# A change to a kernel

A Trainium2 kernel in raw Bass. Each change is traced through the code before it is run; then its result is given, and at the end why.

## The inputs

From the reference program:

~~~python
D_MODEL = 1024
BATCH = 1
SEQ = 256
DEPTH = 2
GRID_W = 64
CTX_LEN = 256
HEAD_DIM = 64
N_SLOTS = D_MODEL // HEAD_DIM
CONV_CH = D_MODEL // 2
CONV_W = 3
NA_HEADS = N_SLOTS // 2
NA_ROWS = 8
NA_COLS = 16
SWA_HEADS = N_SLOTS // 2
SWA_KV_HEADS = max(1, SWA_HEADS // 4)
SWA_WINDOW = 128
BLOCK = 128
DIFF_HEADS = N_SLOTS // 4
D_FF = 256 * math.ceil(8 * D_MODEL / 3 / 256)
N_EXPERTS = 8
TOP_K = 2
D_FF_EXPERT = D_FF // 2
ROPE_THETA = 10000.0
EPS = 1e-6
NEG = -1e30
N_EVEN = (DEPTH + 1) // 2
N_ODD = DEPTH // 2
NA_W = NA_HEADS * HEAD_DIM
EV_Q = 3 * CONV_CH + NA_W
EV_KV = 2 * NA_W
EV_OUT = CONV_CH + NA_W
C_Q = SWA_HEADS * HEAD_DIM
C_KV = SWA_KV_HEADS * HEAD_DIM
D_QK = DIFF_HEADS * 2 * HEAD_DIM
D_V = DIFF_HEADS * 2 * HEAD_DIM
OD_Q = C_Q + D_QK
OD_KV = 2 * C_KV + D_QK + D_V
OD_OUT = C_Q + D_V
NORM_EPS = 1e-6
D_FF_2 = 2816
CONV_CH_2 = 1024
CONV_WIDTH = 31
SSM_D_INNER = 1024
SSM_HEAD_DIM = 64
SSM_HEADS = SSM_D_INNER // SSM_HEAD_DIM
SSM_GROUPS = 2
def setup_inputs(seed=0):
    out = dict(first_inputs(seed))
    for name, value in second_inputs(seed + 1).items():
        if name != "x":
            out[name + "_2"] = value
    return out
def setup_inputs(seed=0):
    import zlib
    import numpy as np
    out = dict(_drawn_inputs(seed))
    spreads = {}
    factors = {'ev_q_g': 8.0,
     'ev_k_g': 8.0,
     'ev_rpb': 8.0,
     'od_cq_g': 8.0,
     'od_ck_g': 8.0,
     'od_sink': 8.0,
     'od_dq_g': 6.592,
     'od_dk_g': 3.808,
     'od_lam_q1': 2.892,
     'od_lam_k2': 4.086,
     'od_subln_g': 3.364,
     'conv_dw_b_2': 2.708,
     'conv_ln_b_2': 5.211,
     'ssm_conv_b_2': 3.173}
    for name, (base, spread) in spreads.items():
        noise = np.random.default_rng([zlib.crc32(name.encode()), seed]).standard_normal(out[name].shape)
        drawn = base * np.exp(spread * noise) if base else spread * noise
        out[name] = jnp.asarray(drawn.astype(out[name].dtype))
    for name, factor in factors.items():
        out[name] = (out[name] * factor).astype(out[name].dtype)
    return out
~~~

## The kernel

This version passes the check below. Parts that the changes do not touch are left out, as marked.

~~~python
from contextlib import ExitStack
import concourse.bass as bass
from concourse import mybir
import numpy as np
F32 = mybir.dt.float32
F32R = mybir.dt.float32r
ACT = mybir.ActivationFunctionType
ALU = mybir.AluOpType
AX = mybir.AxisListType
P = 128
TOK = 256
NT = TOK // P
D = 1024
KD = D // P
# ... lines 15 to 51 left out
        self.eng, self.sem, self.plan, self.key, self.n = eng, sem, plan, key, 0
# ... lines 53 to 66 left out
    after = (i[:, None] > i[None, :]) * 1.0
# ... lines 68 to 73 left out
    before = np.broadcast_to((e[None, :] < e[:, None]).reshape(1, -1) * 1.0, (P, EXPERTS * EXPERTS))
# ... lines 75 to 97 left out
def program(nc, a, out, plan):
# ... lines 99 to 102 left out
    def sem(name):
        if name not in sems:
            sems[name] = ctx.enter_context(nc.semaphore(name))
        return sems[name]
# ... lines 107 to 118 left out
    spad = sb("spad", [P, KD, P], F32R)
    kb = sb("kb", [P, 5 * P + 64 + 2 + TOK + 1])
    ident, upto, after = kb[:, 0:P], kb[:, P:2 * P], kb[:, 2 * P:3 * P]
    pick_lat, pick_ctx = kb[:, 3 * P:4 * P], kb[:, 4 * P:5 * P]
    before = kb[:, 5 * P:5 * P + 64]
# ... lines 124 to 148 left out
    def region(prefix, **parts):
        inner = ExitStack()
        got = {}
        for name, (shape, dt) in parts.items():
            got[name] = inner.enter_context(nc.sbuf_tensor(f"{prefix}_{name}", shape, dt))
# ... lines 154 to 186 left out
    psum = [ctx.enter_context(nc.psum_tensor(f"bank{i}", [P, N], F32)) for i in range(8)]
    G, U, O, T = psum[0:2], psum[2:4], psum[4:6], psum[6:8]
# ... lines 189 to 226 left out
    class Split:
# ... lines 228 to 278 left out
        def first(self):
            self.until = None
            for _ in range(2):
# ... lines 282 to 284 left out
    class Use:
# ... lines 286 to 289 left out
        def tile_by_tile(self, xh, xl, k0, kt, n, banks, start, stop, mark=False):
            cut = 1 if kt == 2 else 2
            for t, bank in enumerate(banks):
# ... lines 293 to 296 left out
                for j, (b0, b1) in enumerate(((0, cut), (cut, kt))):
# ... lines 298 to 300 left out
                    for k in range(b0, b1):
                        xk_h, xk_l = xh[:, k0 + k, tok], xl[:, k0 + k, tok]
                        w_h, w_l = whi[s][:, k - b0, 0:n], wlo[s][:, k - b0, 0:n]
                        nc.tensor.matmul(bank[:, 0:n], xk_h, w_h, start=start and k == 0, stop=False)
                        nc.tensor.matmul(bank[:, 0:n], xk_h, w_l, start=False, stop=False)
                        ins = nc.tensor.matmul(bank[:, 0:n], xk_l, w_h, start=False, stop=stop and k == kt - 1)
# ... lines 307 to 312 left out
        def unit(self, xh, xl, k0, kt, n, banks, start, stop):
# ... lines 314 to 316 left out
            for j, (b0, b1) in enumerate(((0, cut), (cut, kt))):
# ... lines 318 to 322 left out
                for t, bank in enumerate(banks):
                    for k in range(b0, b1):
# ... lines 325 to 329 left out
                        nc.tensor.matmul(bank[:, 0:n], xk_h, whi[s][:, wk, 0:n], start=first, stop=False)
                        ins = nc.tensor.matmul(bank[:, 0:n], xk_h, wlo[s][:, wk, 0:n], start=False,
                                               stop=last and xl is None)
                        if xl is not None:
                            ins = nc.tensor.matmul(bank[:, 0:n], xk_l, whi[s][:, wk, 0:n], start=False,
# ... lines 335 to 391 left out
    class FfnPe(Ffn):
# ... lines 393 to 400 left out
        def pair(self, n, former, also=None):
            self.eng.wait_ge(sem("silu_done"), self.pairs.at(0))
            self.s.unit(xhi, xlo, 0, 4, n, G, True, False)
# ... lines 404 to 407 left out
            self.s.unit(xhi, xlo, 4, 4, n, G, False, True)
            self.eng.wait_ge(sem("product_ready"), self.pairs.at(0))
            self.eng.wait_ge(sem("y_done"), self.ys.at(0))
            self.s.unit(xhi, xlo, 0, 4, n, U, True, False)
            self.s.unit(xhi, xlo, 4, 4, n, U, False, True)
            self.pairs.n += 1
        def down(self, f, by_tile=False):
            ws = widths(f)
            last_tile = (len(ws) - 1) * 4
            for c, banks in enumerate((O, U)):
# ... lines 418 to 431 left out
    class FfnAct(Ffn):
# ... lines 433 to 445 left out
        def pair(self, n, former, tile, roots=None):
            def silu():
# ... lines 448 to 450 left out
                for t in range(NT):
                    ins = nc.scalar.activation(sg[:, t, 0:n], G[t][:, 0:n], ACT.Silu,
# ... lines 453 to 459 left out
        def down(self, f, post=None):
            ws = widths(f)
            last = len(spans(f // P)) - 1
            for c, banks in enumerate((O, U)):
                for n, _ in enumerate(spans(f // P)):
# ... lines 465 to 470 left out
    class FfnDve(Ffn):
# ... lines 472 to 483 left out
        def pair(self, n, former, tile, also=None, roots=None):
            def product():
# ... lines 486 to 488 left out
                for t in range(NT):
                    if self.raw:
                        ins = nc.vector.scalar_tensor_tensor(out=hs[:, t, 0:n], in0=U[t][:, 0:n], scalar=row_root(t),
                                                             in1=sg[:, t, 0:n], op0=ALU.mult, op1=ALU.mult)
                        continue
                    ins = nc.vector.tensor_tensor(hs[:, t, 0:n], sg[:, t, 0:n], U[t][:, 0:n], ALU.mult)
# ... lines 495 to 500 left out
        def down(self, f, post=None):
            ws = widths(f)
            last = len(spans(f // P)) - 1
            for c, banks in enumerate((O, U)):
# ... lines 505 to 511 left out
                for n, _ in enumerate(spans(f // P)):
# ... lines 513 to 564 left out
    def project_pe(e, s, xs, cols_, tag, extra=None, order=None, by_tile=False):
        for i, c in enumerate(blocks(cols_, order)):
            n = min(N, cols_ - c)
            if e.outs.n >= 3:
                e.eng.wait_ge(sem("out_done"), e.outs.n - 2)
            total = sum(k for _, _, k in xs)
            done = 0
            for xh, xl, k in xs:
                for k0 in range(0, k, 4):
                    banks = (G, U, O)[e.outs.n % 3]
# ... lines 575 to 582 left out
    def project_act(e, s, k, cols_, to, extra=None, post=None, order=None, scale=None, roots=None):
        for i, c in enumerate(blocks(cols_, order)):
            n = min(N, cols_ - c)
            banks = (G, U, O)[e.outs.n % 3]
            def take():
                if post:
                    post(c // N, banks)
                    e.eng.sem_inc(sem("out_done"), 1)
# ... lines 591 to 596 left out
                ins.then_inc(sem("out_done"), 1)
            for u in range(k // P // 4):
                if post and c + N >= cols_ and u == k // P // 4 - 1:
                    s.last(lambda done: post(1, banks, done))
                    e.eng.sem_inc(sem("out_done"), 1)
# ... lines 602 to 606 left out
    def project_dve(e, s, k, cols_, extra=None, post=None, order=None):
        for i, c in enumerate(blocks(cols_, order)):
            banks = (G, U, O)[e.outs.n % 3]
# ... lines 610 to 636 left out
    def norm_banks(e, projection):
        if not projection:
            return U + O
        pairs = [G, U, O]
        pairs.pop(e.outs.n % 3)
        return pairs[0] + pairs[1]
    def norm_act(e, src, tag, scale, shift, *deps):
        banks = norm_banks(e, tag[:3] == "in_")
        rms_act(e, src, tag, *deps)
        for k in range(KD):
            if k % 2 == 0:
                e.after(f"{tag}:xT{k // 2}")
            bank = banks[k // 2][:, (k % 2) * TOK:(k % 2) * TOK + TOK]
            bias = shift(k) if shift else 0.0
            e.put(nc.scalar.activation(xf[:, k, :], bank, ACT.Identity, bias=bias, scale=scale(k)),
# ... lines 652 to 664 left out
            e.link(nc.vector.tensor_copy(hi[:, sl, :].rearrange(flat), xf[:, sl, :].rearrange(flat)))
            e.put(nc.vector.tensor_tensor(lo[:, sl, :].rearrange(flat), xf[:, sl, :].rearrange(flat),
                                          hi[:, sl, :].bitcast(F32).rearrange(flat), ALU.subtract),
                  (f"{tag}:x{b}", tag + ":x"))
    def norm_pe(e, tag, *deps):
        banks = norm_banks(e, tag[:3] == "in_")
        e.after(*deps)
        for t in range(NT):
            e.after(f"{tag}:xn{t}")
            for b in range(4):
                for k in range(2):
                    c = k * TOK + t * P
                    kk = 2 * b + k
                    ins = nc.tensor.transpose(banks[b][:, c:c + P], tmp[:, t, kk * P:kk * P + P], ident)
                if t == NT - 1:
                    e.put(ins, f"{tag}:xT{b}")
    def turn_banks(e, tag, posted):
        taken = {None: (), "ffn": (1,), "proj": ((e.outs.n - 1) % 3,)}[posted]
        first = e.outs.n % 3 if tag[:3] == "in_" else 0
        pair = next(i for i in (2, 0, 1) if i not in taken and i != first)
        return (G, U, O)[pair], T
    def raw_pe(e, s, tag, of, posted):
        banks = turn_banks(e, tag, posted)
        def turn(t, half):
            e.after(f"{of}:h{t}{half}")
            for k in range(4):
                ins = nc.tensor.transpose(banks[t][half][:, k * P:k * P + P],
                                          h[:, t, (4 * half + k) * P:(4 * half + k) * P + P], ident)
            e.put(ins, f"{tag}:xT{t}{half}")
        turn(0, 0)
        turn(0, 1)
        turn(1, 0)
        def second_tile():
            turn(1, 1)
            e.after(f"{tag}:x10")
        s.needs[(0, 0)] = lambda: e.after(f"{tag}:x00")
        s.needs[(1, 0)] = second_tile
        s.needs[(0, 4)] = lambda: e.after(f"{tag}:x01")
        s.needs[(1, 4)] = lambda: e.after(f"{tag}:x11")
    def raw_act(e, s, tag, of, gain_, posted):
        banks = turn_banks(e, tag, posted)
        def high(t, half):
            e.after(f"{tag}:xT{t}{half}")
            for k in range(4):
                e.put(nc.scalar.activation(xhi[:, 4 * half + k, t * P:t * P + P], banks[t][half][:, k * P:k * P + P],
                                           ACT.Copy, scale=gain_(4 * half + k)), f"{tag}:hi{t}{half}")
        def squares(t):
            e.after(f"{of}:h{t}1")
            e.put(nc.scalar.activation(tmp[:, t, :], h[:, t, :], ACT.Square, scale=D ** -0.5, accum_out=row_root(t)),
                  f"{tag}:ss{t}")
        high(0, 0)
        high(0, 1)
        if posted:
            s.late(0)
        high(1, 0)
        if posted:
            s.late(1)
        squares(0)
        high(1, 1)
        squares(1)
    def raw_dve(e, s, tag, of, gain_, posted):
        banks = turn_banks(e, tag, posted)
        def low(t, half):
            e.after(f"{tag}:hi{t}{half}")
            for k in range(4):
                kk, tok = 4 * half + k, slice(t * P, t * P + P)
                e.put(nc.vector.scalar_tensor_tensor(out=xlo[:, kk, tok], in0=banks[t][half][:, k * P:k * P + P],
                                                     scalar=gain_(kk), in1=xhi[:, kk, tok].bitcast(F32),
                                                     op0=ALU.mult, op1=ALU.subtract), (f"{tag}:x{t}{half}", f"{tag}:x"))
        low(0, 0)
        if posted:
            resid2_dve(e, of, 1, 1)
            s.late(0)
        low(1, 0)
        low(0, 1)
        if posted:
            s.late(1)
        low(1, 1)
    def raw_pool(e, tag):
        for t in range(NT):
# ... lines 745 to 750 stand in the diff
    row1, gates1 = R_F["row"], R_F["gates1"]
    has_columns = lambda c: c // 2 in (0, 1, 3, 4)
    column_part = {0: 0, 1: 1, 3: 2, 4: 3}
    def chunk_pe(e, s, c):
        if c >= 2 and has_columns(c - 2):
            e.after(f"mod1 cols{c - 2}")
        elif c >= 2:
            e.after(f"mod1 row{c - 2}")
        for k0 in (0, 4):
            s.unit(spad, None, k0, 4, N, [O[c % 2]], k0 == 0, k0 == 4)
    def chunk_columns_pe(e, c):
        e.after(f"mod1 row{c}")
        for i in range(4):
            ins = nc.tensor.matmul(O[c % 2][:, 2 * i:2 * i + 2], row1[0:4, c % 2, i * P:i * P + P], pick[0:4, :],
                                   start=True, stop=True)
        e.put(ins, f"mod1 cols_ps{c}")
    def chunk_act(e, c):
        part, c0 = c // 2, c * N % D
        to = row1[0:4, c % 2, :] if has_columns(c) else gates1[0:4, part // 3, c0:c0 + N]
        e.put(nc.scalar.activation(to, O[c % 2][0:4, :], ACT.Copy), f"mod1 row{c}")
    def chunk_columns_dve(e, c):
        e.after(f"mod1 cols_ps{c}")
        part, k0 = c // 2, c % 2 * 4
        bias = cols[:, 4, 8 * part + k0:8 * part + k0 + 4].rearrange("p (k o) -> p k o", o=1).broadcast_to([P, 4, 2])
        e.link(nc.vector.tensor_tensor(mod1[:, column_part[part], k0:k0 + 4, :],
                                       O[c % 2][:, 0:8].rearrange("p (k s) -> p k s", s=2), bias, ALU.add),
               (f"mod1 cols{c}", "mod1:cols"))
        if c % 2 == 1 and part in (1, 4):
            i = part // 4
            for st in range(2):
                e.link(nc.vector.scalar_tensor_tensor(out=scal1[:, i, :, st], in0=mod1[:, 2 * i + 1, :, st],
                                                      scalar=1.0, in1=(gain1, gain2)[i](1), op0=ALU.add,
                                                      op1=ALU.mult), "mod1")
    def dense_mod_pe(e, f, first):
        former = None
        for j, n in enumerate(widths(FF)):
            turn_columns = (lambda c=first + j - 1: chunk_columns_pe(e, c)) \
                if j and has_columns(first + j - 1) else None
            f.pair(n, former, turn_columns)
            chunk_pe(e, f.s, first + j)
            former = n
        e.after(f"mod1 row{first + CHUNKS - 1}")
        f.down(FF)
    def dense_mod_act(e, f, first):
        former = None
        for j, n in enumerate(widths(FF)):
            f.pair(n, former, (j - 1) * 4)
            f.s.step()
            f.s.step(lambda: chunk_act(e, first + j))
            former = n
        f.down(FF)
    def dense_mod_dve(e, f, first):
        former = None
        for j, n in enumerate(widths(FF)):
            c = first + j - 1
            f.pair(n, former, (j - 1) * 4, (lambda: chunk_columns_dve(e, c)) if j and has_columns(c) else None)
            f.s.step()
            f.s.step()
            former = n
        f.down(FF)
    def gates1_pool(e, *deps):
        e.after(*deps)
        for g, part in enumerate((2, 5)):
            side_load(e, gates1[4:5, g, :], a["ada_b"][1:2, part * D:part * D + D], "gates1 bias")
    def gates1_copy_pool(e):
        e.after("res_f1:gate", f"mod1 row{2 * CHUNKS - 1}")
        loaded(e, "gates1 bias", 2)
        side_load(e, gates[0:5, :, :], gates1[0:5, :, :], "gates1")
        loaded(e, "gates1")
    GATES = (psum[6], psum[7])
    def resid_pe(e, tag, pick_, g, *deps, banks=GATES):
        e.after(*deps)
        for c in range(2):
            ins = nc.tensor.matmul(banks[c][:, :], pick_[0:5, :], gates[0:5, g, c * N:c * N + N],
                                   start=True, stop=True)
        e.put(ins, tag + ":gate")
    def resid_dve(e, hh, tag, outs=None, banks=GATES):
        e.after(tag + ":gate")
        if outs is not None:
            e.eng.wait_ge(sem("out_done"), outs)
# ... lines 831 to 862 left out
    def setup_act(e):
        e.after("scol")
        e.link(nc.scalar.activation(ssig[:, :], psum[4][:, 0:16], ACT.Silu), "silu c")
        e.after("spad zero")
        sv = ssig[:, :].rearrange("p (s k) -> p k s", s=2)
        e.link(nc.scalar.activation(spad[:, :, 0:2], sv, ACT.Copy), "spad hi")
    def setup_dve(e):
# ... lines 870 to 872 left out
        e.link(nc.vector.memset(spad[:, :, :].rearrange("p k c -> p (k c)").bitcast(F32), 0.0), "spad zero")
        e.after("spad hi")
        sv = ssig[:, :].rearrange("p (s k) -> p k s", s=2)
        e.link(nc.vector.tensor_tensor(spad[:, :, 2:4], sv, spad[:, :, 0:2].bitcast(F32), ALU.subtract), "spad")
# ... lines 877 to 903 left out
    def mod_chunk_pe(e, s):
        if e.outs.n >= 3:
            e.eng.wait_ge(sem("out_done"), e.outs.n - 2)
        bank = (G, U, O)[e.outs.n % 3][0]
        for k0 in (0, 4):
            s.unit(spad, None, k0, 4, N, [bank], k0 == 0, k0 == 4)
# ... lines 910 to 915 left out
    def mod_pe(e, s, l, ffn):
        e.after("spad")
        e.eng.wait_ge(sem("y_done"), ffn.ys.n)
        for _ in EARLY:
            mod_chunk_pe(e, s)
        e.eng.wait_ge(sem("out_done"), e.outs.n)
# ... lines 922 to 925 left out
    def late_pe(e, s, l, st):
        def turn_():
            e.eng.wait_ge(sem("out_done"), e.outs.n - 1)
# ... lines 929 to 931 left out
    def mod_chunk_act(e, s, c):
        bank = (G, U, O)[e.outs.n % 3][0]
# ... lines 934 to 937 left out
        def take():
            nc.scalar.activation(to, bank[0:4, :], ACT.Copy).then_inc(sem("out_done"), 1)
# ... lines 940 to 958 left out
    def mod_dve(e, s, l):
        for _ in EARLY:
# ... lines 961 to 973 left out
    SC, PT = psum[0:2], psum[2:4]
    ITEM = Count()
    def attn_pe(e, base, items, ready, *deps):
        e.after(*deps)
        last = len(items)
        def scores(i):
# ... lines 980 to 984 left out
            bank = SC[i % 2]
            n = it["n"]
            adds = it["adds"]
            nc_last = nc.tensor.matmul(bank[:, 0:n], it["q"], it["k"], start=True, stop=not adds)
            for j, (l_, r_) in enumerate(adds):
                nc_last = nc.tensor.matmul(bank[:, 0:r_.shape[-1]], l_, r_, start=False, stop=j == len(adds) - 1)
# ... lines 991 to 1106 left out
        both = p_e[:, st, t, 1536:2560].rearrange("p (a h d) -> p a h d", a=2, d=HD)
# ... lines 1108 to 1117 left out
    def even_ctx_dve(e, i, outs):
        if i < NT:
            if i == 0:
                e.eng.wait_ge(sem("out_done"), outs)
# ... lines 1122 to 1137 left out
    def even_lat_act(e, i, outs):
        if i in (6, 7):
            if i == 6:
                e.eng.wait_ge(sem("out_done"), outs + 3)
            even_squares_act(e, 0, i - 6)
    def even_ctx_act(e, i, outs):
        if i == 4:
            even_q_out(e, 0, T)
        if i == 6:
            e.eng.wait_ge(sem("out_done"), outs + 3)
# ... lines 1148 to 1156 left out
        if i == 19:
            even_q_out(e, 1, (G, U, O)[(outs + 10) % 3])
# ... lines 1159 to 1164 left out
    def even_ctx_pe(e, i):
# ... lines 1166 to 1178 left out
        if i == 4:
            e.after("convT0", "qk_e:1")
            e.put(turn_pairs(T, rows_(1), 2048), "kT_ps1")
            e.eng.wait_ge(sem("out_done"), e.outs.n - 1)
            e.put(turn_pairs((G, U, O)[(e.outs.n + 1) % 3], rows_(1), 1536), "qT_ps1")
# ... lines 1184 to 1334 left out
    def odd_q_act(e, i, outs):
        if i in (4, 8):
            e.eng.wait_ge(sem("out_done"), outs + i // 2)
# ... lines 1338 to 1340 left out
    def odd_q_dve(e, i, outs):
        if i == 4:
            e.after("odd tables")
            e.eng.wait_ge(sem("out_done"), outs + 2)
# ... lines 1345 to 1360 left out
    def odd_k_act(e, i, outs):
# ... lines 1362 to 1365 left out
        if i == 4:
            e.eng.wait_ge(sem("out_done"), outs + 2)
# ... lines 1368 to 1380 left out
    def odd_k_dve(e, i, outs):
        if i in (0, 1):
            if i == 0:
                e.eng.wait_ge(sem("out_done"), outs - 1)
            odd_products_dve(e, i, K_PARTS)
            for hd, n, _ in K_PARTS:
# ... lines 1387 to 1418 left out
    def odd_k_pe(e):
        e.eng.wait_ge(sem("out_done"), e.outs.n)
# ... lines 1421 to 1498 left out
    UNITS = [(2, 2, n) for n in widths(FE) for _ in range(PER_PAIR)] + \
        [(min(2, kt), max(0, kt - 2), N) for _ in range(2) for _, kt in EXPERT_SPANS]
# ... lines 1501 to 1509 left out
    def router_pe(e):
        for k in range(KD):
            e.after(f"moe:xf{k}")
            for t in range(NT):
                ins = nc.tensor.matmul(G[t][:, 0:EXPERTS], xf[:, k, t * P:t * P + P],
                                       router[:, k * EXPERTS:(k + 1) * EXPERTS], start=k == 0, stop=k == KD - 1)
        e.put(ins, "logits")
        for t in range(NT):
            for k in range(KD):
                ins = nc.tensor.transpose((T, U)[t][k // 4][:, k % 4 * P:k % 4 * P + P], xf[:, k, t * P:t * P + P],
# ... lines 1520 to 1522 left out
        at = lambda i: G[0][:, 64 + 8 * i:72 + 8 * i]
# ... lines 1524 to 1541 left out
    def router_dve(e):
        e.after("logits")
        for t in range(NT):
            e.link(nc.vector.tensor_copy(logits[:, t, :], G[t][:, 0:EXPERTS]))
# ... lines 1546 to 1552 left out
        e.link(nc.vector.tensor_copy(kept[:, 0, :], G[0][:, 80:88]))
# ... lines 1554 to 1559 left out
        for t in range(NT):
            e.link(nc.vector.tensor_tensor(mask[:, t, :], mask[:, t, :], G[0][:, 64 + 8 * t:72 + 8 * t], ALU.mult))
            picked_dve(e, mask[:, t, :], slot_of[:, t, :])
        select_dve(e, 0)
        for t in range(NT):
            e.after(f"rows_hi{t}")
            for b in range(2):
                rows = slice(b * N, b * N + N)
                e.put(nc.vector.tensor_tensor(xmlo[:, t, rows], (T, U)[t][b][:, :], xmhi[:, t, rows].bitcast(F32),
# ... lines 1569 to 1587 left out
    def router_act(e):
        for t in range(NT):
            e.after(f"rows_ps{t}")
            for b in range(2):
                e.put(nc.scalar.activation(xmhi[:, t, b * N:b * N + N], (T, U)[t][b][:, :], ACT.Copy), f"rows_hi{t}")
# ... lines 1593 to 1599 left out
    FIRST_BANKS = (G + O, T + U)
    def select_pe(e, i):
        banks = G if i else T
# ... lines 1603 to 1611 left out
    def gather_pe(e, i, r, first=None):
        n = wide(i) * P
        for banks, rows in ((first[0:2], xmhi), (first[2:4], xmlo)) if first else ((G, xmhi), (T, xmlo)):
# ... lines 1615 to 1628 left out
    def gather_act(e, i, r):
        w = wide(i)
        e.after(f"moe_ps{i}{r}")
        for banks, x_ in ((G, xhi), (T, xlo)):
# ... lines 1633 to 1636 left out
    def select_act(e, i):
        e.after(f"sel_ps{i}")
        for j in range(wide(i)):
            bank = (G if i else T)[j]
            e.put(nc.scalar.activation(share[:, j:j + 1], bank[:, TOK:TOK + 1], ACT.Copy))
            e.put(nc.scalar.activation(selT[:, i % 2, j, :], bank[:, 0:TOK], ACT.Copy), f"selT{i}")
    def sum_banks(i):
        return [O, T] if wide(i) == 2 else [(G[1], O[1]), (U[1], T[1])]
    def scatter_pe(e, i):
        w = wide(i)
        e.after(f"selT{i}")
        for c in range(2):
            for t in range(NT):
                bank = sum_banks(i)[c][t]
                for j in range(w):
                    for part in (ohi, olo):
                        first = j == 0 and part is ohi and (w == 2 or i == 3)
                        last = j == w - 1 and part is olo and (w == 2 or i == EXPERTS - 1)
                        ins = nc.tensor.matmul(bank[:, :], selT[:, i % 2, j, t * P:t * P + P],
                                               part[:, j, c * N:c * N + N], start=first, stop=last)
        e.put(ins, f"scattered{i}")
    def added_dve(e, i):
        e.after(f"scattered{i}")
        for c in range(2):
            for t in range(NT):
                part = y[:, t, c * N:c * N + N]
                bank = sum_banks(i)[c][t]
                if i == 0:
                    e.put(nc.vector.tensor_copy(part, bank[:, :]), f"added{i}")
                else:
                    e.put(nc.vector.tensor_tensor(part, part, bank[:, :], ALU.add), f"added{i}")
    def experts_pe(e, f):
# ... lines 1669 to 1681 left out
        for i in range(EXPERTS):
            w = wide(i)
            former = None
            for j, n in enumerate(widths(FE)):
# ... lines 1686 to 1688 left out
                s.unit(xhi, xlo, 0, 4, n, G[:w], True, False)
# ... lines 1690 to 1701 left out
                s.unit(xhi, xlo, 4, 4, n, G[:w], False, True)
                e.eng.wait_ge(sem("product_ready"), f.pairs.at(0))
                e.eng.wait_ge(sem("y_done"), f.ys.at(0))
                s.unit(xhi, xlo, 0, 4, n, U[:w], True, False)
                s.unit(xhi, xlo, 4, 4, n, U[:w], False, True)
# ... lines 1707 to 1709 left out
            for c, banks in enumerate((O, U)):
# ... lines 1711 to 1738 left out
    def experts_act(e, f):
        s = f.s
        def turned_hi(i, n, tile):
            def work():
                e.eng.wait_ge(sem("turned"), f.pairs.at(0))
                for hi_, _, bank in turned_views(i, n, tile):
                    ins = nc.scalar.activation(hi_, bank, ACT.Copy)
# ... lines 1746 to 1749 left out
        for i in range(EXPERTS):
            w = wide(i)
            former = None
            for j, n in enumerate(widths(FE)):
                def silu():
                    e.eng.wait_ge(sem("product_ready"), f.pairs.at(0))
                    for t in range(w):
                        ins = nc.scalar.activation(sg[:, t, 0:n], G[t][:, 0:n], ACT.Silu)
# ... lines 1758 to 1773 left out
            s.step(lambda: out_hi(0, O))
# ... lines 1775 to 1780 left out
            s.step(lambda: out_hi(1, U))
            f.ys.n += 2
    def experts_dve(e, f):
        s = f.s
        def turned_lo(i, n, tile):
            def work():
                e.eng.wait_ge(sem("turned_hi"), f.pairs.at(0))
                for hi_, lo_, bank in turned_views(i, n, tile):
                    ins = nc.vector.tensor_tensor(lo_, bank, hi_.bitcast(F32), ALU.subtract)
# ... lines 1790 to 1792 left out
        for i in range(EXPERTS):
            w = wide(i)
            former = None
            for j, n in enumerate(widths(FE)):
                def product():
# ... lines 1798 to 1800 left out
                    for t in range(w):
                        ins = nc.vector.scalar_tensor_tensor(out=hs[:, t, 0:n], in0=sg[:, t, 0:n],
                                                             scalar=share[:, t:t + 1], in1=U[t][:, 0:n],
# ... lines 1804 to 1821 left out
            s.step(lambda: out_lo(0, O))
            s.step()
            s.step()
            s.step(lambda: out_lo(1, U))
# ... lines 1826 to 2093 left out
    def ssm_pe(e):
# ... lines 2095 to 2127 left out
        def diagonal(i):
            c, quad_ = i // 4, i % 4
            bank = psum[4 + 2 * c + quad_ // 2]
            for j in range(4):
                hd = quad_ * 4 + j
                ins = nc.tensor.matmul(bank[:, (hd % 8) * HD:(hd % 8) * HD + HD], mt[i % 2][:, j, :],
# ... lines 2134 to 2287 left out
    def dil_pe(e, i):
        if 1 <= i <= 6:
            r = i - 1
            e.eng.wait_ge(sem("out_done"), e.outs.n - 1)
# ... lines 2292 to 2357 left out
    with ctx:
        block = ctx.enter_context(nc.Block())
        @block.sync
        def _(sp):
# ... lines 2362 to 2366 left out
            for _ in range(2):
# ... lines 2368 to 2378 left out
                    sp.wait_ge(sem("dve_done"), n)
# ... lines 2380 to 2394 left out
            if STAGES == 4:
                for _ in range(2):
# ... lines 2397 to 2401 left out
                    sp.wait_ge(sem("dve_done"), n)
# ... lines 2403 to 2405 left out
        def _(g):
# ... lines 2407 to 2446 left out
        def _(act):
# ... lines 2448 to 2523 left out
        def _(dve):
# ... lines 2525 to 2541 left out
            e.eng.wait_ge(sem("out_done"), e.outs.n)
# ... lines 2543 to 2576 left out
                resid_dve(e, h, "res_o", e.outs.n)
            if on(4):
                moe_norm_dve(e)
                router_dve(e)
                experts_dve(e, f)
                resid_dve(e, h, "res_m", banks=(psum[0], psum[6]))
            if on(5):
                roots = lambda tag: lambda: e.after(f"{tag}:root0", f"{tag}:root1")
                raw_dve(e, s, "a0", "res_m", lambda k: gain_b2(0, 0)[:, k:k + 1], None)
                dense(f, post_dve(e, "ra0", 0), roots("a0"))
                raw_dve(e, s, "in_h", "ra0", lambda k: gain_b2(0, 2)[:, k:k + 1], "ffn")
                s.with_(lambda i: head_dve(e, i))
                project_dve(e, s, D, HYB - SSM_H)
                s.with_(None)
                e.eng.wait_ge(sem("out_done"), e.outs.n)
                conf_dve(e)
                ssm_dve(e)
                norm_dve(e, y, "ssm", (R_G2["x2hi"], R_G2["x2lo"]))
                rh = post_dve(e, "rh", 1)
                project_dve(e, s, 2 * D, D, post=lambda c, banks, done=None: rh(c, banks, done) if done
                            else e.link(rh(c, banks)))
            if on(6):
                for i, (tag, l, g_, of, posted) in enumerate((("a1", 0, 4, "rh", "proj"), ("b0", 1, 0, "ra1", "ffn"))):
                    raw_dve(e, s, tag, of, lambda k: gain_b2(l, g_)[:, k:k + 1], posted)
                    dense(f, post_dve(e, "r" + tag, 2 + i), roots(tag))
                raw_dve(e, s, "in_at", "rb0", lambda k: gain_b2(1, 2)[:, k:k + 1], "ffn")
                project_dve(e, s, D, QKV)
                every, raw_take = dil_every(e, ATT0[4])
                attn_dve(e, ATT0[4], A_ITEMS, None, every=every)
                raw_take(5)
                merge_dve(e, ATT0[4])
                cut_x(e, "cat_a", range(2), lambda b: f"att_a:oT{b}")
                rat = post_dve(e, "rat", 4)
                project_dve(e, s, D // 2, D, post=lambda c, banks, done=None: rat(c, banks, done) if done
                            else e.link(rat(c, banks)))
                raw_dve(e, s, "b1", "rat", lambda k: gain_b2(1, 4)[:, k:k + 1], "proj")
                dense(f, post_dve(e, "rb1", 5), roots("b1"))
                resid2_dve(e, "rb1", 1, 1)
        @block.tensor
        def _(pe):
            e = Engine(pe, "pe")
            s = Use(pe)
            f = FfnPe(pe, s)
            pe.sem_inc(sem("turned"), 1)
            setup_pe(e)
            mod_pe(e, s, 0, f)
            for st in range(2):
                norm_pe(e, f"in_e{st}")
                follow(e, s, f"in_e{st}")
                chunks = late_pe(e, s, 0, st)
                def also(i):
                    chunks(i)
                    if st:
                        even_ctx_pe(e, i)
                project_pe(e, s, [(xhi, xlo, KD)], 6 * N, f"in_e{st}", also, EV_ORDER)
            e.eng.wait_ge(sem("out_done"), e.outs.n)
            for st in range(2):
                if st:
                    conv_pe(e, 1)
                def ready(e, i):
                    if st == 0 and i % NT == 0:
                        e.after(f"bias{i // NT}")
                attn_pe(e, ATT0[st], E_ITEMS[st], ready, f"qT{st}", "kT0", "kT1", "qT1", f"convT{st}", f"convU{st}",
                        f"odd zeros{st}")
                heads_out_pe(e, f"att_e{st}")
                follow(e, s, f"cat_e{st}")
                project_pe(e, s, [(xhi, xlo, KD)], D, f"out_e{st}")
                resid_pe(e, f"res_e{st}", (pick_lat, pick_ctx)[st], 0)
            if on(2):
                for st in range(2):
                    norm_pe(e, f"ff{st}")
                    follow(e, s, f"ff{st}")
                    dense_mod_pe(e, f, st * CHUNKS)
                    resid_pe(e, f"res_f{st}", (pick_lat, pick_ctx)[st], 1)
            if on(3):
                for st, n in enumerate((OW, OW - OQ)):
                    norm_pe(e, f"in_o{st}")
                    follow(e, s, f"in_o{st}")
                    project_pe(e, s, [(xhi, xlo, KD)], n, f"in_o{st}", (lambda i: odd_q_pe(e, i)) if st else None)
                odd_k_pe(e)
# ... lines 2657 to 2673 stand in the diff
                project_pe(e, s, [(xhi, xlo, KD)], HYB - SSM_H, "in_h", lambda i: head_pe(e) if i == 0 else None)
# ... lines 2675 to 2681 stand in the diff
                for tag, of, posted in (("a1", "rh", "proj"), ("b0", "ra1", "ffn")):
                    raw_pe(e, s, tag, of, posted)
                    dense(f)
                raw_pe(e, s, "in_at", "rb0", "ffn")
                project_pe(e, s, [(xhi, xlo, KD)], QKV, "in_at", lambda i: dil_pe(e, i))
# ... lines 2687 to 2693 stand in the diff
                dense(f)
def kernel(**inputs):
    import concourse.bacc as bacc
    from concourse.bass_utils import run_bass_kernel_spmd as run
    arrays = {k: np.ascontiguousarray(v) for k, v in inputs.items()}
    arrays.update(constants())
    rows, width = TOK // 64, 64
    r, c = np.arange(rows), np.arange(width)
    dr = np.clip(np.arange(rows)[None, :] - r[:, None] + 7, 0, 14)
    dc = np.clip(c[None, :] - c[:, None] + 15, 0, 30)
    laid = arrays["ev_rpb"][0][:, dr[:, None, :, None], dc[None, :, None, :]]
    laid = laid.reshape(8, NT, P, TOK).transpose(0, 2, 1, 3)
    arrays["k_rpb"] = np.ascontiguousarray(laid.reshape(8, P, NT * TOK))
    def build(plan):
        nc = bacc.Bacc("TRN2", target_bir_lowering=False, num_devices=1)
        aps = {k: nc.dram_tensor(f"in_{k}", v.shape, mybir.dt.from_np(v.dtype), kind="ExternalInput").ap()
               for k, v in arrays.items()}
        o = nc.dram_tensor("out_0", (1, TOK, D), F32, kind="ExternalOutput").ap()
        program(nc, aps, o, plan)
        return nc
    plan = {"old": {}, "dry": True, "stop": STOP}
    build(plan)
    plan = {"old": plan["new"], "dry": False, "stop": STOP}
    nc = build(plan)
    res = run(nc, [{f"in_{k}": v for k, v in arrays.items()}], core_ids=[0])
    return res.results[0]["out_0"]
~~~

## The check

Each version is built for the chip and then run in the instruction-level simulator with its race detector on. The run must end, and the outputs must be finite and agree with the reference within bounds. A version can fail by a data race, a semaphore race, a deadlock, NaN or inf, wrong values, a read of memory that it has not written, or a refusal by the build. The simulator fills memory that was never written with NaN and refuses most reads of bytes that still belong to an earlier tile.

## Change 1, to the kernel above

~~~diff
--- before.py
+++ after.py
@@ -745,6 +745,9 @@
             e.after(f"{tag}:ss{t}")
             e.link(nc.gpsimd.tensor_scalar(row_root(t), row_root(t), EPS, None, ALU.add))
             e.link(nc.gpsimd.tensor_tensor(row_root(t), row_root(t), mhalf[:, 0:1], ALU.pow), f"{tag}:root{t}")
+    def idle_products(bank, n):
+        for _ in range(n):
+            nc.tensor.matmul(bank[:, :], spad[:, 0, :], spad[:, 0:4, :], start=True, stop=True)
     def follow(e, s, tag, pairs=4):
         for b in range(pairs):
             s.needs[2 * b] = lambda b=b: e.after(f"{tag}:x{b}")
@@ -2657,17 +2660,21 @@
                 attn_pe(e, ATT0[2], W_ITEMS, None, "ckT", "dkT", "dkT0", "qoT1", "band")
                 heads_out_pe(e, "att_w")
                 attn_pe(e, ATT0[3], D_ITEMS, None, "att_w:oT")
+                idle_products(psum[0], 18)
                 heads_out_pe(e, "att_d")
                 follow(e, s, "cat_o")
                 project_pe(e, s, [(xhi, xlo, KD)], D, "out_o")
                 loaded(e, "gates1")
                 resid_pe(e, "res_o", pick_lat, 0)
             if on(4):
+                e.eng.wait_ge(sem("out_done"), e.outs.n - 2)
+                idle_products((G, U, O)[e.outs.n % 3][0], 14)
                 norm_pe(e, "moe")
                 router_pe(e)
                 experts_pe(e, f)
                 resid_pe(e, "res_m", pick_lat, 1, banks=(psum[0], psum[6]))
             if on(5):
+                idle_products(psum[2], 7)
                 raw_pe(e, s, "a0", "res_m", None)
                 dense(f)
                 raw_pe(e, s, "in_h", "ra0", "ffn")
@@ -2675,7 +2682,9 @@
                 e.eng.wait_ge(sem("out_done"), e.outs.n)
                 conf_pe(e)
                 ssm_pe(e)
+                idle_products(psum[7], 11)
                 norm_pe(e, "ssm")
+                idle_products(psum[7], 18)
                 e.after("ssm:x")
                 project_pe(e, s, [(xhi, xlo, KD), (R_G2["x2hi"], R_G2["x2lo"], KD)], D, "out_h", by_tile=True)
             if on(6):
@@ -2687,7 +2696,9 @@
                 e.eng.wait_ge(sem("out_done"), e.outs.n)
                 attn_pe(e, ATT0[4], A_ITEMS, lambda e, i: e.after(f"raw{i // 8 - 2}") if i % 8 == 0 and i >= 16
                         else None, "dilqk2", "dilqk5", "masks", "qa last zeros")
+                idle_products(psum[0], 18)
                 heads_out_pe(e, "att_a", lambda t: tmp[:, 1, :] if t else raw_out(0))
+                idle_products(psum[0], 6)
                 follow(e, s, "cat_a", 2)
                 project_pe(e, s, [(xhi, xlo, KD // 2)], D, "out_a", by_tile=True)
                 raw_pe(e, s, "b1", "rat", "proj")
~~~

### Trace

1. The hunks in order.
   - `idle_products(bank, n)` is new: PE matmuls from `spad[:, 0, :]` and `spad[:, 0:4, :]` into a whole bank, start and stop both True, with no wait and no increment.
   - After `attn_pe(e, ATT0[3], ...)`: 18 into `psum[0]`.
   - In `on(4)`: a wait on `out_done`, then 14 into `(G, U, O)[e.outs.n % 3][0]`.
   - In `on(5)`: 7 into `psum[2]`.
   - After `ssm_pe(e)`: 11 into `psum[7]`; after `norm_pe(e, "ssm")`: 18 more.
   - After `attn_pe(e, ATT0[4], ...)`: 18 into `psum[0]`; after `heads_out_pe(e, "att_a", ...)`: 6 more.

2. Are the operands legal? `spad` is `[P, KD, P]` in F32R. The stationary slice is 128x128; the moving slice is 4*128 = 512 columns, and the output is 512 fp32 = 2048 bytes, one bank exactly. `chunk_pe` already multiplies from `spad`. It is allocated by `sb`, outside the `region` helper.

3. Are its bytes written? `setup_dve` memsets all of `spad` to 0.0; ACT then fills columns 0:2 and DVE columns 2:4. `mod_pe` opens with `e.after("spad")` on this same queue. Finite data throughout, so no NaN arises here.

4. Does a start=True product damage an open group? It clears has_written over its bank. Every insertion stands between whole calls on the PE queue, and the groups printed beside them are already stopped. What matters is whether another engine still reads the bank: the Trainium skill's PSUM page says hardware does not arbitrate, and access must be guarded by bank and quadrant.

5. Site `ATT0[3]`, `psum[0]`. `SC[i % 2]` places even items' scores there. Is the last even score still being read? PE must later consume that item's probabilities, which come after the score read. The waits inside `attn_pe` are left out, but this dependence points to safety.

6. Site `on(4)`. `out_o` has D / N = 2 units, in slots (n-2)%3 and (n-1)%3; the product takes n%3, last used by unit n-3. Zero-based unit n-3 is finished at `out_done` = n-2, exactly the value waited for. `resid_pe` uses `psum[6]` and `psum[7]`. The attention reads that could touch this bank precede `cat_o:x`, which `follow` demands before `out_o`. These dependences close this place.

7. Site `on(5)`, `psum[2]` = U[0]. Its last experts use is the second down half, read by `out_hi(1, U)` and `out_lo(1, U)`. The final `scatter_pe` consumes `ohi` and `olo`, which those reads make. `sum_banks` gives O,T or G[1],O[1],U[1],T[1], never U[0]; `resid_pe` takes 0 and 6. The wait lines for scatter are left out, but its data need those reads.

8. Site `ssm`, first 11. What lives in `psum[7]`? `bank = psum[4 + 2 * c + quad_ // 2]`, with `c, quad_ = i // 4, i % 4`. For i = 0, bank 4; i = 3, bank 5; i = 4, bank 6; i = 6 and i = 7, bank 7. So bank 7 holds the last diagonal results: heads 8..15 of the second token tile.

9. Who orders the reader of that bank against the idle products? PSUM results must be taken out by ACT or DVE, here on the way to `y`, which `norm_dve(e, y, "ssm", ...)` normalises after `ssm_dve(e)`. The first PE wait that covers that chain is `e.after(f"{tag}:xn{t}")` inside `norm_pe`. The 11 products are issued before that line, and carry no wait of their own. The tail of `ssm_pe` is left out; a final PE wait for the reader would be needed to close this, and none is printed. Finite zeros and products would overwrite the result, while PE write and engine read share the bank.

10. The second ssm batch follows `norm_pe`, whose `xn` waits cover both tiles of `y`; its own banks are U + O, 2 to 5. `psum[7]` is free there.

11. Site `ATT0[4]`: the first batch resembles step 5. The second follows `heads_out_pe`; its banks are left out, so whether bank 0 holds transposes awaiting a copy stays undecided.

12. Weighing: sites 5 to 7 and 10 hold on the printed dependence. Step 9 is the fault met first: an unguarded PE overwrite of bank 7 while the last state-space results are still to be read, which the race detector would report before any value comparison. The remaining doubt is the unseen tail of `ssm_pe`. The forecast is a PSUM data race.

Verdict before the run: it fails with a data race (chance of passing: 35 in 100).

### Result

The version failed with a data race.

~~~text
PsumBankConflict: PSUM bank conflict (core 0): DVE READ(bank7) and the earlier PE WRITE(bank7) both use PSUM bank 7, partitions 0-31, and nothing orders them: the earlier instruction is PE instruction #8872 and engine DVE is only synchronized with PE instructions through #8861.
Prior Instruction I-21035 :  PE Matmult out=[dt.float32@bank7_set:[[512, 128], [1, 512]]] in=[dt.float32r@spad_set:[[1024, 128], [1, 512]], dt.float32r@spad_set:[[1024, 128], [1, 128]]] start_tensor_calc=True stop_tensor_calc=True tile_size=(128, 128) tile_position=(0, 0) 
Current Instruction I-9678 : DVE TensorTensor wait:S[pe_done]>=149 out=[dt.float32@y_set+1536:[[2048, 128], [1, 512]]] in=[dt.float32@y_set+1536:[[2048, 128], [1, 512]], dt.float32@bank7_set:[[512, 128], [1, 512]]] op=AluOpType.add  update:S[dve_done]++1
~~~

## Trying a fix

Step 9 found this fault. PE #8872 is the last of the 11 `spad` products after `ssm_pe(e)`: #8861 plus 11. The DVE add reads `bank7` into `y_set+1536`, tile 1's second half, knowing PE only through #8861. PE needs a wait behind that read; `ssm:xn1` depends on it.

~~~diff
--- before.py
+++ after.py
@@ -2683,4 +2683,5 @@
                 conf_pe(e)
                 ssm_pe(e)
+                e.after("ssm:xn1")
                 idle_products(psum[7], 11)
                 norm_pe(e, "ssm")
~~~

The normalised tile 1 needs all of `y[:, 1, :]`, so `ssm:xn1` comes after the DVE add out of bank 7, and the products then follow that read. `norm_pe` waits for the same name before any `ssm:xT` signal, so no cycle is added, and no tile or count changes. The main risk is a hidden conflict on bank 0 at the `att_a` sites, above all the 6 products after `heads_out_pe`, whose banks are left out. Chance of passing: 77 in 100.

The patched version passed the check.

The pass confirms that a PE wait on `ssm:xn1` orders the 11 products behind the DVE read of bank 7; the patched version was not run on a chip. It cures the fault but adds more order than needed: that name comes after the normalising of tile 1, so the products give up their overlap with it, and the transposes of tile 0 in `norm_pe` now wait for tile 1 as well. That it follows the read, and that no cycle arises, rested on left-out lines. The later sites were not tested alone.

## Why change 1 failed

The rule is that another engine's access to a PSUM bank and quadrant must be ordered against the PE's writes to the same bank and quadrant; it comes from the Trainium skill's PSUM page. Before the change, the PE calls printed after `ssm_pe` put nothing in bank 7 ahead of the `xn` waits, and `norm_pe` itself writes only U and O. On a chip, a product that ran before the read would overwrite unread sums, and one that overlapped the read would raise `PSUM_COLLISION` and mostly return wrong data to the reader (not run).

The trace in hindsight. The forecast was right. Steps 8 and 9 decided it and hold. Step 9 rested on the left-out tail of `ssm_pe`, and the message settles that point. Steps 5, 7 and 11 rested on left-out waits. The patched version keeps those products and passed, which settles them for the check but not for a chip.

To carry over. When filler matmuls are added to keep the PE busy, find for each chosen bank the last result held there and the PE-side wait for that result's reader; a producer's increment reaches only the matmuls before it.
